# MLP input norm split per column quarter, with relu-squared evacuation partly moved to ScalarE

A Trainium2 kernel in Tile, reviewed for correctness before it was run.

## The reference

~~~python
import math
import jax
import jax.numpy as jnp
from jax import lax
import numpy as np
D_MODEL = 1024
BATCH = 1
SEQ = 1024
DEPTH = 1
DEC_BATCH = 1
DEC_SEQ = 64
PAST_LEN = 512
CHUNK = 64
Q_BLOCK = 128
D_MIX = D_MODEL
D_ATTN = D_MIX // 2
D_SSM = D_MIX - D_ATTN
N_HEADS = 8
QK_NOPE = 64
QK_ROPE = 32
V_DIM = D_ATTN // N_HEADS
KV_LORA = 256
Q_LORA = 768
ROPE_THETA = 10000.0
SSM_GROUP = 16
N_SSM_GROUPS = D_SSM // SSM_GROUP
SSM_STATE = 64
D_FF = 4 * D_MODEL
D_IN = Q_LORA + KV_LORA + QK_ROPE + D_SSM
SPLITS = (Q_LORA, Q_LORA + KV_LORA, Q_LORA + KV_LORA + QK_ROPE)
SOFTMAX_SCALE = (QK_NOPE + QK_ROPE) ** -0.5
EPS = 1e-6
NEG_INF = -1e30
kernel_name = "hybrid_mla_s5_streaming_step"
def rmsnorm(x, g):
    xf = x.astype(jnp.float32)
    y = xf * lax.rsqrt(jnp.mean(xf * xf, axis=-1, keepdims=True) + EPS)
    return (y * g.astype(jnp.float32)).astype(x.dtype)
def apply_rope(x, pos):
    rdim = x.shape[-1]
    half = rdim // 2
    inv_freq = ROPE_THETA ** (-(jnp.arange(half, dtype=jnp.float32) * 2.0) / rdim)
    ang = pos.astype(jnp.float32)[:, None] * inv_freq[None, :]
    cos = jnp.cos(ang)[None, :, None, :]
    sin = jnp.sin(ang)[None, :, None, :]
    xf = x.astype(jnp.float32)
    x1, x2 = xf[..., :half], xf[..., half:]
    return jnp.concatenate([x1 * cos - x2 * sin, x1 * sin + x2 * cos], axis=-1).astype(x.dtype)
def chunk_attention(q, k, v, q_pos, k_pos):
    s = jnp.einsum("bqhd,bkhd->bhqk", q, k, preferred_element_type=jnp.float32) * SOFTMAX_SCALE
    visible = (k_pos[None, :] // CHUNK) <= (q_pos[:, None] // CHUNK)
    s = jnp.where(visible[None, None], s, NEG_INF)
    p = jax.nn.softmax(s, axis=-1)
    return jnp.einsum("bhqk,bkhd->bqhd", p.astype(v.dtype), v)
def mla_attention(q, k, v, q_pos, k_pos):
    bsz, t = q.shape[0], q.shape[1]
    if t <= Q_BLOCK:
        return chunk_attention(q, k, v, q_pos, k_pos)
    nb = t // Q_BLOCK
    qb = q.reshape(bsz, nb, Q_BLOCK, N_HEADS, q.shape[-1]).transpose(1, 0, 2, 3, 4)
    pb = q_pos.reshape(nb, Q_BLOCK)
    ob = lax.map(lambda args: chunk_attention(args[0], k, v, args[1], k_pos), (qb, pb))
    return ob.transpose(1, 0, 2, 3, 4).reshape(bsz, t, N_HEADS, V_DIM)
def s5_discretize(a_re, a_im, log_step):
    dt = jnp.exp(log_step.astype(jnp.float32))[:, None]
    lr, li = a_re.astype(jnp.float32), a_im.astype(jnp.float32)
    mag = jnp.exp(lr * dt)
    lb_re, lb_im = mag * jnp.cos(li * dt), mag * jnp.sin(li * dt)
    nr, ni = lb_re - 1.0, lb_im
    den = lr * lr + li * li
    coef_re = (nr * lr + ni * li) / den
    coef_im = (ni * lr - nr * li) / den
    return lb_re, lb_im, coef_re, coef_im
def _ssm_combine(e1, e2):
    a1r, a1i, b1r, b1i = e1
    a2r, a2i, b2r, b2i = e2
    return (a1r * a2r - a1i * a2i,
            a1r * a2i + a1i * a2r,
            a2r * b1r - a2i * b1i + b2r,
            a2r * b1i + a2i * b1r + b2i)
def s5_mixer(u, h0_re, h0_im, a_re, a_im, log_step, b_re, b_im, c_re, c_im, d_skip, w_glu):
    bsz, t, _ = u.shape
    f32 = jnp.float32
    lb_re, lb_im, coef_re, coef_im = s5_discretize(a_re, a_im, log_step)
    uf = u.astype(f32).reshape(bsz, t, N_SSM_GROUPS, SSM_GROUP)
    bu_re = jnp.einsum("btgp,gnp->btgn", uf, b_re.astype(f32))
    bu_im = jnp.einsum("btgp,gnp->btgn", uf, b_im.astype(f32))
    x_re = coef_re * bu_re - coef_im * bu_im
    x_im = coef_re * bu_im + coef_im * bu_re
    h0r, h0i = h0_re.astype(f32), h0_im.astype(f32)
    x_re = x_re.at[:, 0].add(lb_re * h0r - lb_im * h0i)
    x_im = x_im.at[:, 0].add(lb_re * h0i + lb_im * h0r)
    shape = (1, t, N_SSM_GROUPS, SSM_STATE)
    a_r = jnp.broadcast_to(lb_re, shape)
    a_i = jnp.broadcast_to(lb_im, shape)
    _, _, h_re, h_im = lax.associative_scan(_ssm_combine, (a_r, a_i, x_re, x_im), axis=1)
    y = (jnp.einsum("btgn,gpn->btgp", h_re, c_re.astype(f32))
         - jnp.einsum("btgn,gpn->btgp", h_im, c_im.astype(f32))
         + d_skip.astype(f32).reshape(N_SSM_GROUPS, SSM_GROUP) * uf)
    y = jax.nn.gelu(y.reshape(bsz, t, D_SSM))
    y = y * jax.nn.sigmoid(y @ w_glu.astype(f32))
    return y.astype(u.dtype), h_re[:, -1].astype(h0_re.dtype), h_im[:, -1].astype(h0_im.dtype)
def hybrid_layer(x, pos, past_latent, past_k_rope, past_pos, h0_re, h0_im,
                 g_mix, w_in, g_q_a, w_q_up, g_kv_a, w_kv_up, a_re, a_im, log_step,
                 b_re, b_im, c_re, c_im, d_skip, w_glu, g_attn_out, g_ssm_out, w_out,
                 g_mlp, w_up, w_down):
    bsz, t, _ = x.shape
    xn = rmsnorm(x, g_mix)
    c_q, c_kv, k_pe, u = jnp.split(xn @ w_in, SPLITS, axis=-1)
    q = (rmsnorm(c_q, g_q_a) @ w_q_up).reshape(bsz, t, N_HEADS, QK_NOPE + QK_ROPE)
    q = jnp.concatenate([q[..., :QK_NOPE], apply_rope(q[..., QK_NOPE:], pos)], axis=-1)
    latent = rmsnorm(c_kv, g_kv_a)
    k_rope = apply_rope(k_pe[:, :, None, :], pos)[:, :, 0, :]
    if past_latent is None:
        all_latent, all_k_rope, k_pos = latent, k_rope, pos
    else:
        all_latent = jnp.concatenate([past_latent, latent], axis=1)
        all_k_rope = jnp.concatenate([past_k_rope, k_rope], axis=1)
        k_pos = jnp.concatenate([past_pos, pos], axis=0)
    tk = all_latent.shape[1]
    kv = (all_latent @ w_kv_up).reshape(bsz, tk, N_HEADS, QK_NOPE + V_DIM)
    k = jnp.concatenate(
        [kv[..., :QK_NOPE], jnp.broadcast_to(all_k_rope[:, :, None, :], (bsz, tk, N_HEADS, QK_ROPE))],
        axis=-1)
    v = kv[..., QK_NOPE:]
    attn = mla_attention(q, k, v, pos, k_pos).reshape(bsz, t, D_ATTN)
    ssm, h_re, h_im = s5_mixer(u, h0_re, h0_im, a_re, a_im, log_step,
                               b_re, b_im, c_re, c_im, d_skip, w_glu)
    mixed = jnp.concatenate([rmsnorm(attn, g_attn_out), rmsnorm(ssm, g_ssm_out)], axis=-1) @ w_out
    h = x + mixed
    hn = rmsnorm(h, g_mlp)
    h = h + jnp.square(jax.nn.relu(hn @ w_up)) @ w_down
    return h, latent, k_rope, h_re, h_im
def setup_inputs(seed: int = 0) -> dict:
    key = jax.random.key(seed)
    ks = jax.random.split(key, 32)
    f32 = jnp.float32
    nrm = lambda k, shape, scale: jax.random.normal(k, shape, f32) * scale
    gain = lambda k, shape: 1.0 + 0.01 * jax.random.normal(k, shape, f32)
    L, G, N, P = DEPTH, N_SSM_GROUPS, SSM_STATE, SSM_GROUP
    n_idx = jnp.arange(N, dtype=f32)
    a_re = -0.5 + 0.01 * jax.random.normal(ks[6], (L, G, N), f32)
    a_im = math.pi * n_idx[None, None, :] + 0.01 * jax.random.normal(ks[7], (L, G, N), f32)
    log_step = jax.random.uniform(ks[8], (L, G), f32, math.log(1e-3), math.log(1e-1))
    return {
        "x_prompt": nrm(ks[0], (BATCH, SEQ, D_MODEL), 1.0),
        "x_sample": nrm(ks[1], (DEC_BATCH, DEC_SEQ, D_MODEL), 1.0),
        "cache_kv_latent": nrm(ks[2], (L, DEC_BATCH, PAST_LEN, KV_LORA), 1.0),
        "cache_k_rope": nrm(ks[3], (L, DEC_BATCH, PAST_LEN, QK_ROPE), 1.0),
        "state_ssm_re": nrm(ks[4], (L, DEC_BATCH, G, N), 0.5),
        "state_ssm_im": nrm(ks[5], (L, DEC_BATCH, G, N), 0.5),
        "g_mix": gain(ks[9], (L, D_MODEL)),
        "w_in": nrm(ks[10], (L, D_MODEL, D_IN), D_MODEL ** -0.5),
        "g_q_a": gain(ks[11], (L, Q_LORA)),
        "w_q_up": nrm(ks[12], (L, Q_LORA, N_HEADS * (QK_NOPE + QK_ROPE)), Q_LORA ** -0.5),
        "g_kv_a": gain(ks[13], (L, KV_LORA)),
        "w_kv_up": nrm(ks[14], (L, KV_LORA, N_HEADS * (QK_NOPE + V_DIM)), KV_LORA ** -0.5),
        "a_re": a_re,
        "a_im": a_im,
        "log_step": log_step,
        "b_re": nrm(ks[15], (L, G, N, P), (2 * P) ** -0.5),
        "b_im": nrm(ks[16], (L, G, N, P), (2 * P) ** -0.5),
        "c_re": nrm(ks[17], (L, G, P, N), N ** -0.5),
        "c_im": nrm(ks[18], (L, G, P, N), N ** -0.5),
        "d_skip": nrm(ks[19], (L, D_SSM), 1.0),
        "w_glu": nrm(ks[20], (L, D_SSM, D_SSM), D_SSM ** -0.5),
        "g_attn_out": gain(ks[21], (L, D_ATTN)),
        "g_ssm_out": gain(ks[22], (L, D_SSM)),
        "w_out": nrm(ks[23], (L, D_MIX, D_MODEL), D_MIX ** -0.5),
        "g_mlp": gain(ks[24], (L, D_MODEL)),
        "w_up": nrm(ks[25], (L, D_MODEL, D_FF), D_MODEL ** -0.5),
        "w_down": nrm(ks[26], (L, D_FF, D_MODEL), D_FF ** -0.5),
        "g_final": gain(ks[27], (D_MODEL,)),
    }
def reference(x_prompt, x_sample, cache_kv_latent, cache_k_rope, state_ssm_re, state_ssm_im,
              g_mix, w_in, g_q_a, w_q_up, g_kv_a, w_kv_up, a_re, a_im, log_step,
              b_re, b_im, c_re, c_im, d_skip, w_glu, g_attn_out, g_ssm_out, w_out,
              g_mlp, w_up, w_down, g_final):
    layer_weights = (g_mix, w_in, g_q_a, w_q_up, g_kv_a, w_kv_up, a_re, a_im, log_step,
                     b_re, b_im, c_re, c_im, d_skip, w_glu, g_attn_out, g_ssm_out, w_out,
                     g_mlp, w_up, w_down)
    def trunk(x, pos, past_latent, past_k_rope, past_pos, h0_re, h0_im):
        lat_out, kr_out, hr_out, hi_out = [], [], [], []
        for layer in range(DEPTH):
            w_l = [w[layer] for w in layer_weights]
            x, lat, kr, hr, hi = hybrid_layer(
                x, pos,
                None if past_latent is None else past_latent[layer],
                None if past_k_rope is None else past_k_rope[layer],
                past_pos, h0_re[layer], h0_im[layer], *w_l)
            lat_out.append(lat)
            kr_out.append(kr)
            hr_out.append(hr)
            hi_out.append(hi)
        return (rmsnorm(x, g_final), jnp.stack(lat_out), jnp.stack(kr_out),
                jnp.stack(hr_out), jnp.stack(hi_out))
    bp, tp = x_prompt.shape[0], x_prompt.shape[1]
    pos_p = jnp.arange(tp, dtype=jnp.int32)
    h0p = jnp.zeros((DEPTH, bp, N_SSM_GROUPS, SSM_STATE), state_ssm_re.dtype)
    y_prompt, lat_p, kr_p, hr_p, hi_p = trunk(x_prompt, pos_p, None, None, None, h0p, h0p)
    past = cache_kv_latent.shape[2]
    ts = x_sample.shape[1]
    past_pos = jnp.arange(past, dtype=jnp.int32)
    pos_s = past + jnp.arange(ts, dtype=jnp.int32)
    y_sample, lat_s, kr_s, hr_s, hi_s = trunk(x_sample, pos_s, cache_kv_latent, cache_k_rope,
                                              past_pos, state_ssm_re, state_ssm_im)
    return (y_prompt, y_sample, lat_p, kr_p, hr_p, hi_p, lat_s, kr_s, hr_s, hi_s)
_first_inputs = setup_inputs
def setup_inputs(seed=0):
    import zlib
    import numpy as np
    out = dict(_first_inputs(seed))
    spreads = {}
    factors = {'g_mix': 5.486,
     'g_q_a': 8.0,
     'g_kv_a': 5.315,
     'a_re': 47.245,
     'g_attn_out': 200.0,
     'g_ssm_out': 200.0,
     'g_mlp': 181.703,
     'g_final': 200.0}
    for name, (base, spread) in spreads.items():
        noise = np.random.default_rng([zlib.crc32(name.encode()), seed]).standard_normal(out[name].shape)
        drawn = base * np.exp(spread * noise) if base else spread * noise
        out[name] = jnp.asarray(drawn.astype(out[name].dtype))
    for name, factor in factors.items():
        out[name] = (out[name] * factor).astype(out[name].dtype)
    return out
_narrow_inputs = setup_inputs
def setup_inputs(seed=0):
    out = dict(_narrow_inputs(seed))
    wider = {'g_attn_out': 8.05, 'g_ssm_out': 7.57, 'g_mlp': 5.5, 'g_final': 7.03}
    for name, times in wider.items():
        mean = out[name].mean()
        out[name] = (mean + times * (out[name] - mean)).astype(out[name].dtype)
    return out
_drawn_inputs = setup_inputs
def setup_inputs(seed=0):
    import zlib
    import numpy as np
    out = dict(_drawn_inputs(seed))
    spreads = {}
    factors = {}
    for name, (base, spread) in spreads.items():
        noise = np.random.default_rng([zlib.crc32(name.encode()), seed]).standard_normal(out[name].shape)
        drawn = base * np.exp(spread * noise) if base else spread * noise
        out[name] = jnp.asarray(drawn.astype(out[name].dtype))
    for name, factor in factors.items():
        out[name] = (out[name] * factor).astype(out[name].dtype)
    return out
~~~

## The kernel before

This version passed the check below.

Parts that the change does not touch are left out, as marked.

~~~python
import math
from contextlib import ExitStack
import numpy as np
import concourse.bass as bass
import concourse.tile as tile
from concourse import mybir
from concourse._compat import with_exitstack
F32 = mybir.dt.float32
F32R = mybir.dt.float32r
I32 = mybir.dt.int32
AF = mybir.ActivationFunctionType
ALU = mybir.AluOpType
PSUM = bass.MemoryType.PSUM
NT = 1088
NP = 1024
NPAGE = 15
NW = 2
CH = [(0, 384), (384, 384), (768, 320)]
EPS = 1e-6
SCALE = 96.0 ** -0.5
MAGIC = 12582912.0
TWO_PI = 2.0 * math.pi
@with_exitstack
def tile_hybrid_step(ctx: ExitStack, tc: tile.TileContext, I: dict, O: dict):
    nc = tc.nc
    act, dve, pool, pe = nc.scalar, nc.vector, nc.gpsimd, nc.tensor
    const = ctx.enter_context(tc.tile_pool(name="const", bufs=1))
    pages = ctx.enter_context(tc.tile_pool(name="pages", bufs=NPAGE))
    pp_ = ExitStack()
    psum = pp_.enter_context(tc.tile_pool(name="psum", bufs=4, space=PSUM))
    def pg(shape, name, dt=F32):
        return pages.tile(shape, dt, tag="pg", name=name)
    ps1 = psum
    def psb(name):
        return ps1.tile([128, 512], F32, tag="b", name=name)
    def psa(name):
        return ps1.tile([128, 2, 512], F32, tag="a", name=name, bufs=2)
# ... lines 38 to 41 left out
    ident = const.tile([128, 128], F32, name="ident")
    gains = const.tile([128, 40], F32, name="gains")
# ... lines 44 to 46 left out
    ones = const.tile([128, 1], F32, name="ones")
    pool.memset(ones, 1.0)
    hpi = const.tile([128, 1], F32, name="hpi")
    act.activation(hpi, ones, AF.Copy, scale=math.pi / 2)
    kr = const.tile([128, 9, 32], F32, name="kr")
    rs = const.tile([128, 9, 8], F32, name="rs")
    negm = const.tile([128, 9, 8], F32, name="negm")
    qsc = const.tile([128, 9], F32, name="qsc")
    qsn = const.tile([128, 9], F32, name="qsn")
    def tok_tiles(c0, n):
        return [(i, min(128, NT - 128 * i)) for i in range(c0 // 128, (c0 + n + 127) // 128)]
    def col_sums(ps, sq, c0, n, base=0):
        for i, m in tok_tiles(c0, n):
            pe.matmul(ps[:m, i:i + 1], lhsT=sq[:, 128 * i - base:128 * i - base + m], rhs=ones, start=True, stop=True)
    def rsqrt_col(out, ps, dim, tmp, pre=None, eps=EPS):
        v, t = tmp
        if pre is None:
# ... lines 64 to 71 left out
        dve.scalar_tensor_tensor(out, t, 1.5, out, op0=ALU.add, op1=ALU.mult)
    def rows_from(dst, col, c0, n, name):
        ps = psb(name)
        for i, m in tok_tiles(c0, n):
            pe.transpose(ps[:, 128 * i - c0:128 * i - c0 + m], col[:m, i:i + 1].to_broadcast([m, 128]), ident[:m, :m])
        act.copy(dst, ps[:, :n])
    def split_w(raw, w, src, he, le):
        hi, lo = w[:, 0], w[:, 1]
        nc.sync.dma_start(raw, src)
# ... lines 81 to 86 left out
    ph1 = pa.enter_context(tc.tile_pool(name="ph1", bufs=1))
    pt_ = ExitStack()
    ph1t = pt_.enter_context(tc.tile_pool(name="ph1t", bufs=1))
    ps_ = ExitStack()
    phs = ps_.enter_context(tc.tile_pool(name="phs", bufs=1, side="right"))
    def st(shape, name, dt=F32):
        return ph1.tile(shape, dt, tag="st", name=name, bufs=4)
    def raw1(shape, name):
        return ph1.tile(shape, F32, tag="raw", name=name, bufs=2)
    def load_split(src, ncol, name, he="a", le="d"):
        w = ph1.tile([128, 2, ncol], F32R, tag="w", name=name, bufs=NW)
        split_w(raw1([128, ncol], name + "r"), w, src, he, le)
        return w[:, 0], w[:, 1]
    kcs = ph1t.tile([128, 9, 2, 16], F32, name="kcs")
    rcol = ph1.tile([128, 10], F32, name="rcol")
    rc2 = ph1.tile([128, 10], F32, name="rc2")
    ctmp = [ph1.tile([128, 10], F32, name=f"ctmp{j}") for j in range(2)]
# ... lines 104 to 150 left out
    sq_q = const.tile([128, NT], F32, name="sq_q", tag="sqc")
    cq = [None] * 3
    def cq_evac(mt, ci, ps):
# ... lines 154 to 157 left out
        else:
            s_ = ph1t.tile([128, 384], F32, name=f"sqq{mt}_{ci}", tag="sqt", bufs=2)
# ... lines 160 to 167 left out
    U = [None, None]
    a0, a1 = psa("pq0"), psa("pq1")
    acc = [a0[:, 0], a0[:, 1], psb("pq0b")]
    NF = 4
# ... lines 172 to 184 left out
    for kt in range(8):
# ... lines 186 to 193 left out
        if kt == 0:
            w = ph1.tile([128, 2, 1024], F32R, tag="w", name="wa0", bufs=NW)
# ... lines 196 to 216 left out
    xs_ = ph1.tile([128, 2, 8, 128], F32R, tag="w", name="xs_", bufs=NW)
# ... lines 218 to 238 left out
    WP = 3
# ... lines 240 to 246 left out
    EO = '2301'
# ... lines 248 to 257 left out
    sp = phs.tile([128, 608], F32, name="sp")
# ... lines 259 to 265 left out
    iot = phs.tile([128, 272], F32, name="iot")
    nc.sync.dma_start(iot, I["iot"])
    fins = ph1t.tile([128, 2, 16, 2, 2], F32, name="fins")
    Wraw = [phs.tile([128, 2, 4, 32], F32, name=f"Wraw{j}") for j in range(2)]
    Hraw = [phs.tile([128, 2, 5, 32], F32, name=f"Hraw{j}") for j in range(2)]
    Tm = [phs.tile([128, 2, 128], F32R, name=f"Tm{j}") for j in range(2)]
    cnt = [0]
    def small(tag=None):
        cnt[0] += 1
        return phs.tile([128, 16], F32, name=f"sm{cnt[0]}", tag=tag or f"sm{cnt[0]}")
    def tt(out, a, b, op):
        dve.tensor_tensor(out, a, b, op=op)
    def ts2(out, a, s1, s2, o1, o2):
        dve.tensor_scalar(out, a, s1, s2, op0=o1, op1=o2)
    def stt(out, a, s, b, o1, o2):
        dve.scalar_tensor_tensor(out, a, s, b, op0=o1, op1=o2)
    def exp_small(y):
# ... lines 283 to 293 left out
        ei = phs.tile([128, 16], I32, name=f"ei{cnt[0]}", tag="ei")
# ... lines 295 to 321 left out
    pw = ph1t.tile([128, 4, 16, 5], F32, name="pw")
    pwr = phs.tile([128, 3, 16, 4], F32, name="pwr")
# ... lines 324 to 337 left out
    P = lambda k: (pw[:, 0, :, k], pw[:, 1, :, k])
# ... lines 339 to 369 left out
    Bb = phs.tile([128, 2, 16, 16], F32, name="Bb")
# ... lines 371 to 384 left out
    AB = 'x'
    def ssm_pair(p):
        Wr, Hr, T = Wraw[p % 2], Hraw[p % 2], Tm[p % 2]
        Up = U[p // 8][:, p % 8]
        pr = phs.tile([128, 4, 5, 16], F32, name=f"pr{p}", tag="pr")
# ... lines 390 to 424 left out
        tab = phs.tile([128, 3, 272], F32, name=f"tab{p}", tag="tab")
        rt = phs.tile([128, 272], F32, name=f"rt{p}", tag="rt")
# ... lines 427 to 429 left out
        A, B = wk[:, 0], wk[:, 1]
# ... lines 431 to 443 left out
        V = psa(f"V{p}")
# ... lines 445 to 469 left out
        Y = psb(f"Y{p}")
# ... lines 471 to 498 left out
    rx2 = ph1.tile([128, 10], F32, name="rx2")
    rc3 = ph1.tile([128, 10], F32, name="rc3")
# ... lines 501 to 523 left out
    SPM = 7
# ... lines 525 to 574 left out
    def stats_kv():
        pskv = psb("pskv")
        for ci, (c0, n) in enumerate(CH):
            s2 = ph1t.tile([128, 384], F32, name=f"s2{ci}", tag="sqt", bufs=2)
            s3 = ph1t.tile([128, 384], F32, name=f"s3{ci}", tag="sqt", bufs=2)
# ... lines 580 to 586 left out
    def latent(ci):
        c0, n = CH[ci]
        skv = ph1t.tile([128, 384], F32, name=f"skv{ci}", tag="sqt", bufs=2)
# ... lines 590 to 597 left out
    LM = 2
    EV = 2
# ... lines 600 to 606 left out
    YO = [8, 0, 1, 2, 3, 4, 5, 6, 7]
    def y_out(j):
        yT[j] = pg([128, 2, NT], f"yT{j}")
        for i in YO:
            yk = ph1t.tile([128, 8, 32], F32, name=f"yk{j}_{i}", tag="sqt", bufs=2)
            if i < 8:
                dve.transpose(yk, U[j][:, :, 32 * i:32 * i + 32])
            else:
                us = ph1t.tile([128, 8, 32], F32, name=f"uso{j}", tag="sqt", bufs=2)
# ... lines 616 to 633 left out
    YE = 2
# ... lines 635 to 668 left out
    QK = st([128, 1088], "QK", F32R)
# ... lines 670 to 688 left out
    def rotated_sample(ta):
# ... lines 690 to 692 left out
        X = raw1([64, 256], "qrx")
# ... lines 694 to 709 left out
    vn = ph1.tile([64, 4, 2, 128], F32R, name="vn")
# ... lines 711 to 735 left out
    fo = ph1t.tile([128, 2, 16, 2], F32, name="fo", tag="sqt", bufs=2)
    ft = ph1t.tile([128, 4, 16, 2], F32, name="ft", tag="sqt", bufs=2)
# ... lines 738 to 751 left out
    phq = pq_.enter_context(tc.tile_pool(name="phq", bufs=1, side="right"))
    kT_h = phq.tile([128, 2, NP], F32R, name="kT_h")
    kT_l = phq.tile([128, 2, NP], F32R, name="kT_l")
    mrow = phq.tile([128, 256], F32R, name="mrow")
# ... lines 756 to 798 left out
    SQ = st([128, 4, 128], "SQ", F32R)
    kn = [SQ[:, :, 64 * r:64 * r + 64] for r in range(2)]
    qsd = const.tile([128, 2, 4, 128], F32R, name="qsd", tag="sqc")
# ... lines 802 to 813 left out
    aS = const.tile([128, 4, 64], F32, name="aS")
    def head_rows(h):
        if h % 2 == 0:
            return slice(0, 64), 64, slice(0, 96)
        return slice(64, 128), 32, slice(0, 128)
    def load_v(src, nj, name, h, rows=128, dst=None, j0=0):
        if VHP and rows == 128 and nj == 8:
            (pool if VHP == 1 else dve).tensor_copy(dst[:rows, j0:j0 + nj, 0:64], src)
# ... lines 822 to 825 left out
    NMP = 0; STP = 1; VHP = 2
# ... lines 827 to 856 left out
    KR = QK[:, 0:576].rearrange("p (a c) -> p a c", a=2)
    QR = QK[:, 576:1088].rearrange("p (h c) -> p h c", h=8)
    act.copy(KR[0:64], ckr)
    lo_sub(dve, KR[64:96], ckr[0:32], f(KR[0:32]))
    def sample_pair(mt):
        S = psa(f"Ss{mt}")
# ... lines 863 to 881 left out
        PT = [st([128, 5, 128], f"PTs{x}{mt}", F32R) for x in "hl"]
# ... lines 883 to 901 left out
        o = ph1.tile([128, 128], F32, name=f"os{mt}", tag="os", bufs=2)
# ... lines 903 to 911 left out
    HW = 0; HN = 2; H0 = 8
# ... lines 913 to 941 left out
    def early_queries():
        pt_.close()
        phr = pr_.enter_context(tc.tile_pool(name="phr", bufs=1, side="right"))
        qT_h[0] = phr.tile([128, NP], F32R, name="qT_h0")
        qT_l[0] = phr.tile([128, NP], F32R, name="qT_l0")
# ... lines 947 to 958 left out
    vc = [pg([128, 2, 4, 2, 128], "vc0", F32R), ph1.tile([128, 2, 4, 2, 128], F32R, name="vc1", tag="w", bufs=NW)]
# ... lines 960 to 995 left out
    ph2 = pb.enter_context(tc.tile_pool(name="ph2", bufs=1))
    aT = [pg([128, 2, NT], "aT0"), None]
    early = {}
    ORD = [0, 1, 6, 7, 2, 3, 4, 5]
    SB = []
    items = [(h, i) for h in range(8) for i in ORD]
    NBS = [max(ORD[2 * j + 1], ORD[2 * j + 5]) + 1 for j in range(2)]
    def p2(shape, dt, name, tag, bufs):
        if tag in early:
            return early.pop(tag)
        return ph2.tile(shape, dt, name=name, tag=tag, bufs=bufs)
# ... lines 1007 to 1009 left out
    for z, x in ((qT_h, "h"), (qT_l, "l")):
        z[1] = ph2.tile([128, NP], F32R, name=f"qT_{x}1")
# ... lines 1012 to 1026 left out
    def scores(h, i):
        _, _, rk = head_rows(h)
        b = h % 2
        W = 128 * (i + 1)
        S = psb(f"S{h}_{i}")[:, None, :] if i in SB else psa(f"S{h}_{i}")
# ... lines 1032 to 1072 left out
    rinv = const.tile([128, 8, 8], F32, name="rinv")
    sq_a = const.tile([128, NT], F32, name="sq_a", tag="sqc")
# ... lines 1075 to 1104 left out
    LAG = 3
    pend = []
    glu_in = []
    def glu_load():
        for j in range(2):
# ... lines 1110 to 1115 left out
            split_w(p2([128, NP], F32, f"wgr{j}", "P", 3), w, I["w_glu"][j], "a", "p")
            glu_in.append((h_, l_, w))
            yield
    def back(n):
# ... lines 1120 to 1126 left out
        transposes(h, i, Pt, *PTs[h, i // 2])
        ready.append((h, i))
    def flush():
        for g in list(later):
# ... lines 1131 to 1134 left out
        while ready:
# ... lines 1136 to 1138 left out
            if h % 2 == 1 and i == ORD[7]:
                later.append(norm_pair(h // 2))
    ready, later = [], []
    GS, GM = 48, 1
    for n, (h, i) in enumerate(items):
# ... lines 1144 to 1155 left out
        Pt, ex = scores(h, i)
        pend.append((h, i, Pt))
        if len(pend) > LAG:
            back(n)
# ... lines 1160 to 1166 left out
    pb.close()
    pr_.close()
    pq_.close()
    pc = ExitStack()
    ph3 = pc.enter_context(tc.tile_pool(name="ph3", bufs=1))
    def rq(shape, name, dt=F32):
        return ph3.tile(shape, dt, name=name, tag="rq", bufs=6)
    def t384(name):
        return rq([128, 512], name)
    def wr4(shape, name, dt=F32):
        return ph3.tile(shape, dt, name=name, tag="wr", bufs=4)
    def wo4(shape, name, dt=F32):
        return ph3.tile(shape, dt, name=name, tag="wo", bufs=6)
    def load3(src, name, kind, he="a", le="p"):
        if kind == "p":
            w = pg([128, 2, 1024], name, F32R)
            split_w(wo4([128, 1024], name + "r"), w, src, he, le)
            return [w[:, x] for x in range(2)]
        w = [(wr4 if kind == "w" else wo4)([128, 1024], f"{name}{x}", F32R) for x in "hl"]
        raw = wo4([128, 1024], name + "r")
        nc.sync.dma_start(raw, src)
        (act.copy if he == "a" else dve.tensor_copy)(w[0], raw)
        lo_sub(dve if le == "d" else pool, w[1], raw, f(w[0]))
        return w
    cth = ph3.tile([128, 10], F32, name="cth")
    sq_s = rq([128, NT], "sq_s")
    def col_rsqrt(ps, dim, eps=EPS):
        v, o = ps[:, 0:9], cth[:, 0:9]
        dve.tensor_scalar(v, v, 1.0 / dim, eps, op0=ALU.mult, op1=ALU.add)
        act.activation(o, v, AF.Sqrt)
        dve.reciprocal(o, o)
        dve.tensor_tensor(v, v, o, op=ALU.mult)
        stt(v, v, -0.5, o, ALU.mult, ALU.mult)
        stt(o, v, 1.5, o, ALU.add, ALU.mult)
    def norm_sums(name, sq):
        ps = psb(name)
        dve.memset(ps[:, 8:9], 1.0)
        col_sums(ps, sq, 0, NT)
        return ps
    def glu(mt, ci, beside):
# ... lines 1207 to 1209 left out
        for kt in range(4):
            col = 512 * (mt % 2) + 128 * kt
            lh, ll = w[:, 0, col:col + 128], w[:, 1, col:col + 128]
            rh, rl = (glu_in[kt // 2][x][:, kt % 2, c0:c0 + n] for x in range(2))
            pe.matmul(ps[:, :n], lhsT=lh, rhs=rh, start=(kt == 0), stop=False)
# ... lines 1215 to 1222 left out
        y_ = yT[mt // 2][:, mt % 2, c0:c0 + n]
        stt(y_, sg[:, :n], 1.0, y_, ALU.add, ALU.mult)
        def square():
            if mt == 0:
                act.activation(sq_s[:, c0:c0 + n], y_, AF.Square)
            else:
                act.activation(sg[:, :n], y_, AF.Square)
                pool.tensor_tensor(sq_s[:, c0:c0 + n], sq_s[:, c0:c0 + n], sg[:, :n], op=ALU.add)
        glu_last.append(square)
    glu_last = []
    NHE = dict(pra='2', prs='x')
    NLE = dict(pra='012', prs='13')
    def normed(src, gain, rows, hi, lo, name):
        for ci, (c0, n) in enumerate(CH):
            rows_from(rows[:, c0:c0 + n], cth, c0, n, f"{name}{ci}")
            yield
        for ci, (c0, n) in enumerate(CH):
            for kt in range(4):
                z = src[kt // 2][:, kt % 2, c0:c0 + n]
                stt(z, z, gain[:, kt:kt + 1], rows[:, c0:c0 + n], ALU.mult, ALU.mult)
                hh_ = hi[kt // 2][:, kt % 2, c0:c0 + n]
                if str(kt) in NHE[name]:
# ... lines 1245 to 1249 left out
    WHE, WLE = '02', '2357'
# ... lines 1251 to 1256 left out
    NH, NC = NT // 2, NT // 4
    hp = [[pg([128, 8, NC], f"hp{c}{t}") for t in range(2)] for c in range(2)]
    def norm_a():
        for _ in range(3):
# ... lines 1261 to 1264 left out
        yield
        rows = [psa(f"pra{j}") for j in range(2)]
        for ci, (c0, n) in enumerate(CH):
            for i, m in tok_tiles(c0, n):
                pe.transpose(rows[ci // 2][:, ci % 2, 128 * i - c0:128 * i - c0 + m],
                             cth[:m, i:i + 1].to_broadcast([m, 128]), ident[:m, :m])
        yield
        for ci, (c0, n) in enumerate(CH):
            for kt in range(4):
                z = aT[kt // 2][:, kt % 2, c0:c0 + n]
                stt(z, z, g_at[:, kt:kt + 1], rows[ci // 2][:, ci % 2, :n], ALU.mult, ALU.mult)
                hh_, ll_ = (x[kt // 2][:, kt % 2, c0:c0 + n] for x in (ah, al))
                if kt > 1:
# ... lines 1278 to 1283 left out
    def hp_load(c, t):
        c0 = NH * t + NC * c
        nc.scalar.dma_start(hp[c][t], I["x"][:, :, c0:c0 + NC].rearrange("k p c -> p k c"))
    with tc.manual_schedule():
        na = norm_a()
# ... lines 1289 to 1298 left out
        for c, t in ((1, 0), (1, 1)):
            hp_load(c, t)
    sh = [pg([128, 2, NT], f"sh{j}", F32R) for j in range(2)]
    sl = [pg([128, 2, NT], f"sl{j}", F32R) for j in range(2)]
    live = []
    def pump(n=1):
        for _ in range(n):
            for g in list(live):
                try:
                    next(g)
                except StopIteration:
                    live.remove(g)
    def wo_part(w, zh, zl_, c, t, mp):
        c0 = NH * t + NC * c
        ps = psa(f"pw{c}{t}_{mp}")
        for k in range(2):
            m_ = slice(128 * (2 * mp + k), 128 * (2 * mp + k) + 128)
            o = ps[:, k, :NC]
            for kt in range(4):
# ... lines 1318 to 1320 left out
                pe.matmul(o, lhsT=w[kt][1][:, m_], rhs=rh, start=False, stop=(kt == 3))
        o = hp[c][t][:, 2 * mp:2 * mp + 2]
        dve.tensor_tensor(o, ps[:, :, :NC], o, op=ALU.add)
        pump()
    parts = [(c, t) for c in range(2) for t in range(2)]
    order = [(c, t, mp) for mp in range(4) for c, t in parts]
    wo_part(wo, ah, al, *order[0])
    pp_.close()
    psum = ctx.enter_context(tc.tile_pool(name="psum2", bufs=4, space=PSUM))
    dram = ctx.enter_context(tc.tile_pool(name="spill", bufs=1, space=bass.MemoryType.DRAM))
    def psa(name):
        return psum.tile([128, 2, 512], F32, tag="a", name=name)
    def psb(name):
        return psa(name)[:, 0]
    def rows_from(dst, col, c0, n, name):
        ps = psb(name)
        for i, m in tok_tiles(c0, n):
            pe.transpose(ps[:, 128 * i - c0:128 * i - c0 + m], col[:m, i:i + 1].to_broadcast([m, 128]), ident[:m, :m])
        act.copy(dst, ps[:, :n])
    def ssm_norm():
        col_rsqrt(norm_sums("psn_s", sq_s), 512, 4 * EPS)
        yield
        yield
        yield from normed(yT, g_ss, sq_s, sh, sl, "prs")
        wo2.extend(wo_load(4 + kt) for kt in range(4))
    wo2 = []
    for c, t, mp in order[1:2]:
        wo_part(wo, ah, al, c, t, mp)
    live.append(ssm_norm())
    for c, t, mp in order[2:]:
        wo_part(wo, ah, al, c, t, mp)
    while live:
        pump()
    SEQ = "XYXYXZX"
    GO = [1, 2, 3, 4, 5, 6, 7, 0]
    SETS = [(0, 1), *((n,) for n in range(2, 16)), (0, 1), *((16 + 2 * g + jp,) for g in GO for jp in range(2))]
    def w_stream():
# ... lines 1358 to 1364 left out
        for j, ns in enumerate(SETS):
            load(j)
            ss = [ph3.tile([128, 512], F32, name=f"ws{j}_{n}", tag="ws", bufs=2) for n in ns]
            for i in range(7):
                for n, raw, s_ in zip(ns, raws[j], ss):
                    a11, a12, a21, a22 = (raw[q % 2][:, q // 2] for q in range(4))
                    src = s_
                    if i == 0:
                        src = a11
                    elif i == 1:
                        dve.tensor_tensor(s_, a21, a22, op=ALU.add)
                    elif i == 2:
                        dve.tensor_tensor(s_, s_, a11, op=ALU.subtract)
                    elif i == 3:
                        dve.tensor_tensor(s_, a12, s_, op=ALU.subtract)
                    elif i == 4:
                        dve.tensor_tensor(a21, a11, a21, op=ALU.subtract)
# ... lines 1382 to 1384 left out
                    if i == 6 and j == len(SETS) - 1:
                        w = const.tile([128, 2, 512], F32R, name=f"wl{j}_{i}", tag="sqc")
# ... lines 1387 to 1391 left out
                    if i == (2 if len(ns) == 1 else 4) and n == ns[-1] and len(SETS[min(j + 1, len(SETS) - 1)]) == 1:
                        load(j + 1)
                    yield w
            del raws[j]
    wst = w_stream()
    ahead = []
    def w_next():
        w = ahead.pop(0)
        ahead.extend([x for x in [next(wst, None)] if x is not None])
        return w
    hs = dram.tile([128, 8, NT], F32, name="hs")
    rd = [dram.tile([2, 128, 7, NH], F32, name=f"rd{g}") for g in range(8)]
    TT = 68
    col = [ph3.tile([128, 8], F32, name=f"col{j}") for j in range(4)]
    Hop = [[], []]
    def sums(sq, name):
        ps = psb(name + "s")
        for t in range(2):
            for j in range(4):
                pe.matmul(ps[:TT, 4 * t + j:4 * t + j + 1], lhsT=sq[:, t, TT * j:TT * j + TT], rhs=ones,
                          start=True, stop=True)
        return ps
    def inv_rows(ps, name):
        rsqrt_col(col[0][:TT], ps[:TT, 0:8], 1024, [t[:TT] for t in col[1:3]])
        yield
        pr_ = psa(name + "r")
        for t in range(2):
            for j in range(4):
                pe.transpose(pr_[:, t, TT * j:TT * j + TT], col[0][:TT, 4 * t + j:4 * t + j + 1].to_broadcast([TT, 128]),
                             ident[:TT, :TT])
        rows = rq([128, 2, NC], name + "rows")
        act.copy(rows, pr_[:, :, :NC])
        return rows
    nsq = []
    def norm_sq(c, t, mp, part):
        if mp == 1:
            part[c, t] = rq([128, 4, NC], f"ns{c}{t}a")
            act.activation(part[c, t], hp[c][t][:, 0:4], AF.Square)
        elif mp == 3:
            s1, s2 = part[c, t], rq([128, 4, NC], f"ns{c}{t}b")
            act.activation(s2, hp[c][t][:, 4:8], AF.Square)
            e = dve if t else pool
            e.tensor_tensor(s1, s1, s2, op=ALU.add)
            e.tensor_tensor(s1[:, 0:2], s1[:, 0:2], s1[:, 2:4], op=ALU.add)
            e.tensor_tensor(nsq[c][:, t], s1[:, 0], s1[:, 1], op=ALU.add)
            c0 = NH * t + NC * c
            nc.sync.dma_start(hs[:, :, c0:c0 + NC], hp[c][t])
    def mlp_norm(c):
        sq = nsq[c]
        rows = yield from inv_rows(sums(sq, f"n{c}"), f"n{c}")
        yield
        def quarter(k, t):
            for kt in range(4 * k, 4 * k + 4):
                z = hp[c][t][:, kt]
                stt(z, z, g_ml[:, kt:kt + 1], rows[:, t], ALU.mult, ALU.mult)
            return hp[c][t][:, 4 * k:4 * k + 4]
        def operand(src, le):
            h = pg([128, 2, 4, NC], f"ho{c}_{len(Hop[c])}", F32R)
            act.copy(h[:, 0], src)
            lo_sub(le, h[:, 1], src, f(h[:, 0]))
            Hop[c].append(h)
        b11 = quarter(0, 0)
        operand(b11, dve)
        yield
        b12 = quarter(0, 1)
        t1 = rq([128, 4, NC], f"nt1{c}")
        dve.tensor_tensor(t1, b12, b11, op=ALU.subtract)
        operand(t1, dve)
        yield
        b22 = quarter(1, 1)
        t2 = rq([128, 4, NC], f"nt2{c}")
        dve.tensor_tensor(t2, b22, t1, op=ALU.subtract)
        operand(t2, dve)
        yield
        t3 = rq([128, 4, NC], f"nt3{c}")
        dve.tensor_tensor(t3, b22, b12, op=ALU.subtract)
        operand(b22, dve)
        yield
        operand(t3, dve)
        yield
        b21 = quarter(1, 0)
        operand(b21, dve)
        yield
        dve.tensor_tensor(t2, b21, t2, op=ALU.subtract)
        operand(t2, dve)
    def three(o, l, r, first, last):
        (lh, ll), (rh, rl) = l, r
        pe.matmul(o, lhsT=lh, rhs=rh, start=first, stop=False, skip_group_check=True)
        pe.matmul(o, lhsT=lh, rhs=rl, start=False, stop=False, skip_group_check=True)
        pe.matmul(o, lhsT=ll, rhs=rh, start=False, stop=last, skip_group_check=True)
    def up_product(w, o, i, c, first):
        for kt in range(4):
            l = [w[:, x, 128 * kt:128 * kt + 128] for x in range(2)]
            r = [Hop[c][i][:, x, kt] for x in range(2)]
            three(o, l, r, first and kt == 0, kt == 3)
    def relu2(z):
        stt(z, z, 0.0, z, ALU.max, ALU.mult)
    def up_evac(i, o, z):
        if i in (0, 1, 2):
            act.copy(z(*((0, 0), (1, 1), (1, 0))[i]), o)
        elif i in (3, 4, 5):
            z = z(*((1, 0), (1, 1), (0, 0))[i - 3])
            dve.tensor_tensor(z, o, z, op=ALU.add)
            relu2(z)
        else:
            z = z(0, 1)
            act.activation(z, o, AF.Relu)
            stt(z, o, 0.0, z, ALU.max, ALU.mult)
    def up_sums(b, parts):
        g, k = b // 2, b % 2
        rc, re = rq([128, 2, NH], f"rc{b}"), rq([128, 2, NH], f"re{b}")
        out = rd[g][k]
        for cs, (b11, b21, b12, b22) in parts:
            c_, e_ = rc[:, :, cs], re[:, :, cs]
            dve.tensor_tensor(c_[:, 0], b12, b11, op=ALU.subtract)
            dve.tensor_tensor(c_[:, 1], b22, c_[:, 0], op=ALU.subtract)
            dve.tensor_tensor(e_[:, 0], b22, b12, op=ALU.subtract)
            dve.tensor_tensor(e_[:, 1], b21, c_[:, 1], op=ALU.subtract)
            for n, z in ((0, b11), (5, b21), (3, b22)):
                nc.sync.dma_start(out[:, n, cs], z)
            yield
        nc.sync.dma_start(out[:, 1:3], rc)
        nc.sync.dma_start(out[:, 4:7:2], re)
    for _ in range(4):
        ahead.append(next(wst))
    part = {}
    for c in range(2):
        nsq.append(rq([128, 2, NC], f"nsq{c}"))
        for t in range(2):
            for mp in range(4):
                wo_part(wo2, sh, sl, c, t, mp)
                norm_sq(c, t, mp, part)
        live.append(mlp_norm(c))
    Top, rrs = {}, {}
    def rr_load(n):
        for m in range(rr_n[0], min(n + 1, 56)):
            g, i = divmod(m, 7)
            rrs[m] = rq([128, 2, NH], f"rr{g}_{i}")
            nc.sync.dma_start(rrs[m], rd[GO[g]][:, :, i].rearrange("k p c -> p k c"))
            rr_n[0] = m + 1
    rr_n = [0]
    def t_stream():
        for g in range(8):
            Top[g] = []
            for i in range(7):
                rr_load(7 * g + i + 1)
                z = rrs.pop(7 * g + i)
                h = pg([128, 2, 2, NH], f"to{g}_{i}", F32R)
                act.copy(h[:, 0], z)
                lo_sub(dve, h[:, 1], z, f(h[:, 0]))
                Top[g].append(h)
                yield
    tst = t_stream()
    hold = pg([128, 2, 2, 2, NC], "hold")
    def up_pair(c):
        rt = [hold[:, s_] if c == 0 else rq([128, 2, 2, NC], f"rb{s_}") for s_ in range(2)]
        made = {}
        for i, x in enumerate(SEQ):
            first = x not in made
            if first:
                made[x] = psa(f"{x}p{c}")
            for s_ in range(2):
                w = w_next()
                while len(Hop[c]) <= i:
                    pump()
                o = made[x][:, s_, :NC]
                up_product(w, o, i, c, first)
                up_evac(i, o, lambda k, q: rt[s_][:, k, q])
            pump()
            if c == 1 and 1 <= i < 5:
                next(tst)
        return rt
    def up_set(b):
        rt = [rq([128, 2, NH], f"r{x}{b}") for x in "ab"]
        made = {}
        for i, x in enumerate(SEQ):
            w = w_next()
            first = x not in made
            if first:
                made[x] = psa(f"{x}{b}")
            for c in range(2):
                while len(Hop[c]) <= i:
                    pump()
                up_product(w, made[x][:, c, :NC], i, c, first)
            up_evac(i, made[x][:, :, :NC], lambda k, q: rt[k][:, q].rearrange("p (c n) -> p c n", c=2))
            pump()
        for _ in up_sums(b, [(slice(0, NH), [t[:, q] for t in rt for q in range(2)])]):
            pass
    up_pair(0)
    for b in range(2, 16):
        up_set(b)
    rt = up_pair(1)
    def pair_sums():
        for s_ in range(2):
            yield from up_sums(s_, [(c_, [t[:, k, q] for k in range(2) for q in range(2)])
                                    for c_, t in ((slice(0, NC), hold[:, s_]), (slice(NC, NH), rt[s_]))])
            yield
    live.append(pair_sums())
    q4 = [[pg([128, 4, NH], f"q{k}{t}") for t in range(2)] for k in range(2)]
    begun = set()
    def residual(k, t, h):
        z = rq([128, 2, NH], f"rs{k}{t}{h}")
        j = 4 * k + 2 * h
        nc.sync.dma_start(z, hs[:, j:j + 2, NH * t:NH * t + NH])
# ... lines 1596 to 1602 left out
    TAKE = [[(0, 0)], [(1, 1)], [(0, 1)], [(0, 1)], [(1, 1)], [(0, 0)], [(1, 0)]]
# ... lines 1604 to 1611 left out
    for g in range(8):
        for jp in range(2):
            if g == 7 and jp == 1:
                break
            made = {}
            for i, x in enumerate(SEQ):
                w = w_next()
                while g == 0 and jp == 0 and len(Top[0]) < min(7, i + 2):
                    next(tst)
                for jl in range(2):
                    first = (x, jl) not in made
                    if first:
                        made[x, jl] = psa(f"d{x}{g}{jp}{jl}")
                    o = made[x, jl]
                    for c in range(2):
                        dn_product(w, o[:, c, :NC], g, i, jl, c, first)
# ... lines 1628 to 1632 left out
                pump()
    while live:
        pump()
    ws = [w_next() for _ in range(7)]
    sqp = rq([128, 2, 2, NC], "sqp")
    rows = rq([128, 2, 2, NC], "frows")
    made = [{}, {}]
    fs = {}
    def chunk(k, t, c, m):
        return q4[k][t][:, m, NC * c:NC * c + NC]
    def products(i, c, jls=(0, 1)):
        x = SEQ[i]
        if x not in made[c]:
            made[c][x] = psa(f"d{x}7{c}")
        for jl in jls:
            dn_product(ws[i], made[c][x][:, jl, :NC], 7, i, jl, c, i == SEQ.index(x))
    def take(i, c, jls=slice(0, 2)):
        (k, t), = TAKE[i]
        z = chunk(k, t, c, slice(2 + jls.start, 2 + jls.stop))
        dve.tensor_tensor(z, made[c][SEQ[i]][:, jls, :NC], z, op=ALU.add)
    def early(c, t):
        z = rq([128, 2, 2, NC], f"fp{c}{t}")
        for k in range(2):
            act.activation(z[:, k], chunk(k, t, c, slice(0, 2)), AF.Square)
        pool.tensor_tensor(z[:, 0], z[:, 0], z[:, 1], op=ALU.add)
        pool.tensor_tensor(sqp[:, c, t], z[:, 0, 0], z[:, 0, 1], op=ALU.add)
    def square_f(c, t, k, js=slice(0, 2)):
        if (c, t, k) not in fs:
            fs[c, t, k] = wr4([128, 2, NC], f"fs{c}{t}{k}")
        act.activation(fs[c, t, k][:, js], chunk(k, t, c, slice(2 + js.start, 2 + js.stop)), AF.Square)
    def gain_f(c, t, k, h):
        for m in (2 * h, 2 * h + 1):
# ... lines 1665 to 1673 left out
    def col_sum(o, z):
        for j in range(4):
            pe.matmul(o[:TT, j:j + 1], lhsT=z[:, TT * j:TT * j + TT], rhs=ones, start=True, stop=True)
    def norm_f(ps, t):
        v, o = ps[:TT, t, NC:NC + 4], col[t][:TT, 0:4]
        dve.tensor_scalar(v, v, 1.0 / 1024, EPS, op0=ALU.mult, op1=ALU.add)
        act.activation(o, v, AF.Sqrt)
        yield
        dve.reciprocal(o, o)
        dve.tensor_tensor(v, v, o, op=ALU.mult)
        stt(v, v, -0.5, o, ALU.mult, ALU.mult)
        stt(o, v, 1.5, o, ALU.add, ALU.mult)
    def total(ps, t):
        dve.tensor_reduce(ps[:TT, t, NC:NC + 4], ps[:TT, t, NC + 8:NC + 20].rearrange("p (n j) -> p j n", j=4),
                          axis=mybir.AxisListType.X, op=ALU.add)
    def rows_f(ps, bank, t=None):
        t = bank if t is None else t
        for j in range(4):
            pe.transpose(ps[:, bank, TT * j:TT * j + TT], col[t][:TT, j:j + 1].to_broadcast([TT, 128]), ident[:TT, :TT])
    def out_f(c, t, k, h, e):
        (nc.scalar if e else nc.sync).dma_start(O["y"][:, 4 * k + 2 * h:4 * k + 2 * h + 2, NH * t + NC * c:NH * t + NC * c + NC],
                                                chunk(k, t, c, slice(2 * h, 2 * h + 2)))
    def mul_pool(c, t, k, h):
        z = chunk(k, t, c, slice(2 * h, 2 * h + 2))
        pool.tensor_tensor(z, z, rows[:, c, t][:, None, :].to_broadcast([128, 2, NC]), op=ALU.mult)
        out_f(c, t, k, h, 0)
    def mul_dve(ps, c, t, k, m):
        z = chunk(k, t, c, m)
        stt(z, z, g_fi[:, 4 * k + m:4 * k + m + 1], ps[:, t, :NC], ALU.mult, ALU.mult)
    KH = [(k, h) for h in range(2) for k in range(2)]
    with tc.manual_schedule():
# ... lines 1705 to 1733 left out
        take(0, 1)
        fin = psa("fin")
        col_sum(fin[:, 1, NC:], fs[0, 1, 0][:, 0])
        n01 = norm_f(fin, 1)
# ... lines 1738 to 1744 left out
        products(2, 1, (0,))
        zps = made[0]["Z"]
        col_sum(zps[:, 0, NC:], fs[0, 0, 0][:, 0])
        n00 = norm_f(zps, 0)
# ... lines 1749 to 1751 left out
        rows_f(fin, 1)
        act.copy(rows[:, 0, 1], fin[:, 1, :NC])
        for k, h in KH[:2]:
            mul_pool(0, 1, k, h)
# ... lines 1756 to 1774 left out
        for j in range(2):
            take(4, 1, slice(j, j + 1))
            square_f(1, 1, 1, slice(j, j + 1))
            mul_next(1)
        ps = made[1]["Y"]
        products(5, 1)
        zps = made[1]["Z"]
        for j in range(2):
            take(5, 1, slice(j, j + 1))
# ... lines 1784 to 1787 left out
        products(6, 1, (0,))
        sums = ps[:, 1, NC + 8:]
        col_sum(sums, sqp[:, 1, 1])
        for j in range(2):
            col_sum(sums[:, 4 + 4 * j:], fs[1, 1, 1][:, j])
        total(ps, 1)
        n11 = norm_f(ps, 1)
# ... lines 1795 to 1799 left out
        for j in range(2):
            take(6, 1, slice(j, j + 1))
            square_f(1, 0, 1, slice(j, j + 1))
        sums = zps[:, 0, NC + 8:]
        col_sum(sums, sqp[:, 1, 0])
        rows_f(fin, 1)
        rows_f(fin, 0, 1)
        for j in range(2):
            col_sum(sums[:, 4 + 4 * j:], fs[1, 0, 1][:, j])
        act.copy(rows[:, 1, 1], fin[:, 0, :NC])
        for k in range(2):
            mul_pool(1, 1, k, 0)
# ... lines 1812 to 1822 left out
        out_f(1, 1, 1, 1, 0)
        act.copy(rows[:, 1, 0], ps[:, 1, :NC])
        mul_pool(1, 0, 0, 0)
        for k, h in KH[1:]:
# ... lines 1827 to 1838 left out
def _constants(perm):
# ... lines 1840 to 1848 left out
    qcs = np.stack([np.tile(cos.T, (8, 1)), np.tile(sin.T, (8, 1))], 1)
# ... lines 1850 to 1852 left out
    iot = np.concatenate([np.arange(256), np.arange(16)]).astype(f4)
    return {"ident": np.eye(128, dtype=f4), "kcs": kcs, "qcs": qcs, "mrow": mrow,
            "iot": np.broadcast_to(iot, (128, 272))}
def _layout(i):
# ... lines 1857 to 1864 left out
    d["xs"] = xs.reshape(128, 8, 128)
    col = lambda v: v.reshape(-1, 128).T
    d["gains"] = np.concatenate([col(a[k].reshape(-1)) for k in
                                 ("g_mix", "g_q_a", "g_kv_a", "g_attn_out", "g_ssm_out", "g_mlp", "g_final")], 1)
# ... lines 1869 to 1889 left out
    dsk = np.tile(a["d_skip"][0].reshape(16, 32).T, (4, 1))
# ... lines 1891 to 1896 left out
_OUTS = {"y": (128, 8, NT), "lat": (128, 2, NT), "kr": (128, 9, 32), "fin": (128, 2, 16, 2)}
def _build(nc, shapes):
    I = {k: nc.dram_tensor(f"in_{k}_dram", s, F32, kind="ExternalInput").ap() for k, s in shapes.items()}
    O = {k: nc.dram_tensor(f"out_{k}_dram", s, F32, kind="ExternalOutput").ap() for k, s in _OUTS.items()}
# ... lines 1901 to 1922 left out
~~~

## The change

The MLP norm used to run once per column half `c`, after both of its token halves were finished. It now runs once per `(c, t)`, queued by `norm_sq` as soon as that quarter's residual sum is complete, so statistics, row broadcast and Strassen operand preparation overlap the remaining `wo_part` matmuls. The square sums and row factors live in two shared tiles, `nsq` and `rows`. While VectorE prepares operands, `up_pair(0)` and `up_set(2)` do relu-squared on ScalarE.

~~~diff
--- before.py
+++ after.py
@@ -1403,78 +1403,76 @@
     rd = [dram.tile([2, 128, 7, NH], F32, name=f"rd{g}") for g in range(8)]
     TT = 68
     col = [ph3.tile([128, 8], F32, name=f"col{j}") for j in range(4)]
     Hop = [[], []]
-    def sums(sq, name):
-        ps = psb(name + "s")
-        for t in range(2):
-            for j in range(4):
-                pe.matmul(ps[:TT, 4 * t + j:4 * t + j + 1], lhsT=sq[:, t, TT * j:TT * j + TT], rhs=ones,
-                          start=True, stop=True)
-        return ps
-    def inv_rows(ps, name):
-        rsqrt_col(col[0][:TT], ps[:TT, 0:8], 1024, [t[:TT] for t in col[1:3]])
-        yield
-        pr_ = psa(name + "r")
-        for t in range(2):
-            for j in range(4):
-                pe.transpose(pr_[:, t, TT * j:TT * j + TT], col[0][:TT, 4 * t + j:4 * t + j + 1].to_broadcast([TT, 128]),
-                             ident[:TT, :TT])
-        rows = rq([128, 2, NC], name + "rows")
-        act.copy(rows, pr_[:, :, :NC])
-        return rows
-    nsq = []
     def norm_sq(c, t, mp, part):
         if mp == 1:
             part[c, t] = rq([128, 4, NC], f"ns{c}{t}a")
             act.activation(part[c, t], hp[c][t][:, 0:4], AF.Square)
         elif mp == 3:
             s1, s2 = part[c, t], rq([128, 4, NC], f"ns{c}{t}b")
             act.activation(s2, hp[c][t][:, 4:8], AF.Square)
-            e = dve if t else pool
+            e = pool if (c, t) == (1, 0) else dve
             e.tensor_tensor(s1, s1, s2, op=ALU.add)
             e.tensor_tensor(s1[:, 0:2], s1[:, 0:2], s1[:, 2:4], op=ALU.add)
-            e.tensor_tensor(nsq[c][:, t], s1[:, 0], s1[:, 1], op=ALU.add)
+            e.tensor_tensor(nsq[:, c, t], s1[:, 0], s1[:, 1], op=ALU.add)
             c0 = NH * t + NC * c
             nc.sync.dma_start(hs[:, :, c0:c0 + NC], hp[c][t])
-    def mlp_norm(c):
-        sq = nsq[c]
-        rows = yield from inv_rows(sums(sq, f"n{c}"), f"n{c}")
-        yield
-        def quarter(k, t):
+            live.append(mlp_norm(c, t))
+    def mlp_norm(c, t):
+        yield
+        ps = psb(f"n{c}{t}s")
+        for j in range(4):
+            pe.matmul(ps[:TT, j:j + 1], lhsT=nsq[:, c, t, TT * j:TT * j + TT], rhs=ones, start=True, stop=True)
+        v, o = ps[:TT, 0:4], col[c][:TT, 4 * t:4 * t + 4]
+        dve.tensor_scalar(v, v, 1.0 / 1024, EPS, op0=ALU.mult, op1=ALU.add)
+        act.activation(o, v, AF.Sqrt)
+        dve.reciprocal(o, o)
+        dve.tensor_tensor(v, v, o, op=ALU.mult)
+        stt(v, v, -0.5, o, ALU.mult, ALU.mult)
+        stt(o, v, 1.5, o, ALU.add, ALU.mult)
+        yield
+        pr_ = psb(f"n{c}{t}r")
+        for j in range(4):
+            pe.transpose(pr_[:, TT * j:TT * j + TT], col[c][:TT, 4 * t + j:4 * t + j + 1].to_broadcast([TT, 128]),
+                         ident[:TT, :TT])
+        act.copy(rows[:, c, t], pr_[:, :NC])
+        yield
+        def quarter(k):
             for kt in range(4 * k, 4 * k + 4):
                 z = hp[c][t][:, kt]
-                stt(z, z, g_ml[:, kt:kt + 1], rows[:, t], ALU.mult, ALU.mult)
-            return hp[c][t][:, 4 * k:4 * k + 4]
-        def operand(src, le):
+                stt(z, z, g_ml[:, kt:kt + 1], rows[:, c, t], ALU.mult, ALU.mult)
+        def operand(src):
             h = pg([128, 2, 4, NC], f"ho{c}_{len(Hop[c])}", F32R)
             act.copy(h[:, 0], src)
-            lo_sub(le, h[:, 1], src, f(h[:, 0]))
+            lo_sub(dve, h[:, 1], src, f(h[:, 0]))
             Hop[c].append(h)
-        b11 = quarter(0, 0)
-        operand(b11, dve)
-        yield
-        b12 = quarter(0, 1)
+        (b11, b21), (b12, b22) = [[hp[c][x][:, 4 * k:4 * k + 4] for k in range(2)] for x in range(2)]
+        quarter(0)
+        if t == 0:
+            operand(b11)
+            yield
+            quarter(1)
+            return
         t1 = rq([128, 4, NC], f"nt1{c}")
         dve.tensor_tensor(t1, b12, b11, op=ALU.subtract)
-        operand(t1, dve)
-        yield
-        b22 = quarter(1, 1)
+        operand(t1)
+        yield
+        quarter(1)
         t2 = rq([128, 4, NC], f"nt2{c}")
         dve.tensor_tensor(t2, b22, t1, op=ALU.subtract)
-        operand(t2, dve)
+        operand(t2)
         yield
         t3 = rq([128, 4, NC], f"nt3{c}")
         dve.tensor_tensor(t3, b22, b12, op=ALU.subtract)
-        operand(b22, dve)
-        yield
-        operand(t3, dve)
-        yield
-        b21 = quarter(1, 0)
-        operand(b21, dve)
+        operand(b22)
+        yield
+        operand(t3)
+        yield
+        operand(b21)
         yield
         dve.tensor_tensor(t2, b21, t2, op=ALU.subtract)
-        operand(t2, dve)
+        operand(t2)
     def three(o, l, r, first, last):
         (lh, ll), (rh, rl) = l, r
         pe.matmul(o, lhsT=lh, rhs=rh, start=first, stop=False, skip_group_check=True)
         pe.matmul(o, lhsT=lh, rhs=rl, start=False, stop=False, skip_group_check=True)
@@ -1483,21 +1481,28 @@
         for kt in range(4):
             l = [w[:, x, 128 * kt:128 * kt + 128] for x in range(2)]
             r = [Hop[c][i][:, x, kt] for x in range(2)]
             three(o, l, r, first and kt == 0, kt == 3)
-    def relu2(z):
-        stt(z, z, 0.0, z, ALU.max, ALU.mult)
-    def up_evac(i, o, z):
+    def relu2(z, on_act):
+        if on_act:
+            act.activation(z, z, AF.Relu)
+            act.activation(z, z, AF.Square)
+        else:
+            stt(z, z, 0.0, z, ALU.max, ALU.mult)
+    def up_evac(i, o, z, on_act):
         if i in (0, 1, 2):
             act.copy(z(*((0, 0), (1, 1), (1, 0))[i]), o)
         elif i in (3, 4, 5):
             z = z(*((1, 0), (1, 1), (0, 0))[i - 3])
             dve.tensor_tensor(z, o, z, op=ALU.add)
-            relu2(z)
+            relu2(z, on_act)
         else:
             z = z(0, 1)
             act.activation(z, o, AF.Relu)
-            stt(z, o, 0.0, z, ALU.max, ALU.mult)
+            if on_act:
+                act.activation(z, z, AF.Square)
+            else:
+                stt(z, o, 0.0, z, ALU.max, ALU.mult)
     def up_sums(b, parts):
         g, k = b // 2, b % 2
         rc, re = rq([128, 2, NH], f"rc{b}"), rq([128, 2, NH], f"re{b}")
         out = rd[g][k]
@@ -1514,15 +1519,13 @@
         nc.sync.dma_start(out[:, 4:7:2], re)
     for _ in range(4):
         ahead.append(next(wst))
     part = {}
-    for c in range(2):
-        nsq.append(rq([128, 2, NC], f"nsq{c}"))
-        for t in range(2):
-            for mp in range(4):
-                wo_part(wo2, sh, sl, c, t, mp)
-                norm_sq(c, t, mp, part)
-        live.append(mlp_norm(c))
+    nsq, rows = (rq([128, 2, 2, NC], x) for x in ("nsq", "nrows"))
+    for c, t in parts:
+        for mp in range(4):
+            wo_part(wo2, sh, sl, c, t, mp)
+            norm_sq(c, t, mp, part)
     Top, rrs = {}, {}
     def rr_load(n):
         for m in range(rr_n[0], min(n + 1, 56)):
             g, i = divmod(m, 7)
@@ -1555,9 +1558,9 @@
                 while len(Hop[c]) <= i:
                     pump()
                 o = made[x][:, s_, :NC]
                 up_product(w, o, i, c, first)
-                up_evac(i, o, lambda k, q: rt[s_][:, k, q])
+                up_evac(i, o, lambda k, q: rt[s_][:, k, q], c == 0)
             pump()
             if c == 1 and 1 <= i < 5:
                 next(tst)
         return rt
@@ -1572,9 +1575,9 @@
             for c in range(2):
                 while len(Hop[c]) <= i:
                     pump()
                 up_product(w, made[x][:, c, :NC], i, c, first)
-            up_evac(i, made[x][:, :, :NC], lambda k, q: rt[k][:, q].rearrange("p (c n) -> p c n", c=2))
+            up_evac(i, made[x][:, :, :NC], lambda k, q: rt[k][:, q].rearrange("p (c n) -> p c n", c=2), b == 2)
             pump()
         for _ in up_sums(b, [(slice(0, NH), [t[:, q] for t in rt for q in range(2)])]):
             pass
     up_pair(0)
~~~

## The check

The check is the build for the chip, then a run in the instruction-level simulator with its race detector on. The run must end, and the outputs must be finite and agree with the reference within bounds. The ways it can end:

A. it passes
B. a data race: two accesses to the same memory (SBUF, PSUM or DRAM) that nothing orders, a PSUM bank conflict among them
C. a semaphore race: a wait that different increments can meet, or an increment or clear that is not ordered with a wait and can change what the wait sees
D. deadlock or hang: instructions wait on each other for ever, whether the build finds the cycle, the simulator stops, or the run times out
E. NaN or inf turns up in an output or on the way
F. wrong values: finite, but they differ from the reference by more than the check allows
G. a read of memory that was never written or still holds another tile's data, or an access out of bounds
H. the build refuses the kernel: no space, an operand or instruction that the hardware rules do not allow, or a check of the builder such as low-precision accumulation
I. the chip stops the program with an error

## The review, before the run

**Operand order (highest value risk).** `up_product` indexes `Hop[c][i]`, so the two generators per `c` must append in the old order.
- `wo_part` pumps once, and `norm_sq` appends the generator after that pump.
- `mlp_norm(0,0)` gets four pumps during the (0,1) parts: start, stats, rows, then `quarter(0)` with `operand(b11)`. Its fifth pump, at (1,0) mp0, runs `quarter(1)` and returns.
- `mlp_norm(0,1)` starts on that same pump. It makes t1 at (1,0) mp3, then t2, b22, t3 and b21 over (1,1) mp0 to mp3, and the last operand after `up_pair(0)` step 0.
- For `c = 1`, b11 comes at (1,1) mp3, t1 to t3 at `up_pair(0)` steps 3 to 6, and the last two in `up_set(2)` steps 0 and 1.
- The order stays b11, t1, t2, b22, t3, b21, b21−t2. b11 and b21 are normalised before the `t == 1` generator reads them. `pump` walks `live` in order.
- The unpacking `(b11, b21), (b12, b22)` matches the old `quarter(k, t)` views.

**"rq" slots (6).**
- First writes run ns00a, ns00b, nsq, ns01a, nrows, ns01b, ns10a, nt10, ns10b, nt20, nt30, ns11a, ns11b, nt11, nt21, nt31, ra2, rb2.
- `nsq` and `nrows` are long-lived. In the tight stretch nt10, nt20, nt30 and ns11a join them, which makes six.
- ns11b then needs nt10 back. That requires only the t1 operand copy and `t2 = b22 - t1`, neither of which needs ns11b.
- Later, ra2 can take the slot of `nrows`, whose last reader is `quarter(1)` of (1,1). No cycle.
- The largest shape is still 1088 floats, so the tag does not grow.

**Pages (15).**
- At the end of the wo2 loop there are at most four hp, four sh/sl, six Hop[0] and one Hop[1] page. hp[0][1] can already be released after b22 and t3.
- Any wo2 weights held in pages would only delay operands, because the `wo_part` calls do not depend on Hop.
- Later sh/sl go. Seven Hop[0], `hold`, six Hop[1] and hp[1][0] make exactly 15. The last Hop[1] operand takes the slot of hp[1][0], whose final reads are b21 and `t2 = b21 - t2`. This is the same end count as before.

**PSUM.**
- psum2 has four two-bank slots. In `up_pair(0)` X, Y, n11s and n11r take four. Z then waits for Y, n11s or n11r; the n11 tiles drain into `col` and the already allocated `rows`. No cycle.
- Stats columns 0:4 on 68 partitions are all written before `v` is read.

**Ordering.**
- Tile orders the accesses to `nsq`, `rows`, `col` and `hp`.
- The spill `nc.sync.dma_start(hs[...], hp[c][t])` is traced before the in-place gain, so write-after-read covers it.
- Pool sums only quarter (1,0), in SBUF.

**Uninitialised reads.** Each `rows[:, c, t]` gets all 4·68 = 272 columns, and only written quarters of `nsq` are read.

**Python scope.**
- `rows` is now a closure variable and is later rebound to `frows`, but only after `while live: pump()` has emptied the generators.
- `pr_`, `ps`, `v` and `o` are local to `mlp_norm`.
- The removed `sums` and `inv_rows` have no visible caller left. Both visible `up_evac` callers pass the new argument.

**Numerics.**
- The inline Newton step is `o·(1.5 − 0.5·v·o²)` with dim 1024 and EPS, the same form as `norm_f`.
- Relu then Square equals `max(z,0)·z`. At step 6, Square of `Relu(o)` equals the former product.
- The Trainium skill's "PSUM — Partial Sum Buffer" page lets ScalarE and VectorE read and write fp32 PSUM, which is all the chain uses.

**Least trust:** the interlocked rq and page slots from (1,1) mp0 to `up_set(2)`. They work out, with pages exactly full.

A 0.88, B 0.02, C 0.01, D 0.04, E 0.01, F 0.02, G 0.01, H 0.01, I 0.00

Forecast: A

## The result

The version passed the check. It also gave the right result on a Trainium2 chip.

## Which parts matter

Each of these was run through the same check:

- the change without its part at lines 1407 to 1425 (from `def sums(sq, name):`) of the kernel before: passed the check

## Why

The result confirms the whole version. The only partial run kept the old lines from `def sums(sq, name):` on, and it passed too. Once `nsq` is rebound and `mlp_norm` rewritten, no visible line calls those helpers, so deleting them is harmless. That run does not test the reordering itself. What follows is read from the code.

**Operand order.** `up_product` takes `Hop[c][i]` by position, so two generators must fill one list in the old order. `norm_sq` queues a generator after `wo_part` has pumped.
- `mlp_norm(0, 0)` gets four pumps in the (0,1) parts and appends b11 on the last.
- At (1,0) mp0 it runs `quarter(1)` and returns. On that pump `mlp_norm(0, 1)` takes its first step, and it appends t1 three pumps later.
- The second column follows the same spacing and finishes in `up_set(2)`.

b11 and b21 are therefore normalised before the second generator reads them. Had the `t == 1` generator been queued early enough to append first, the products at the swapped positions would pair with the wrong operand: finite wrong values (not run).

**Consumers.** `while len(Hop[c]) <= i: pump()` stays in front of each product. Without it, `up_set(2)` would rely on pump spacing alone, and a shorter schedule would index past the list (not run).

**Spill before gain.** `nc.sync.dma_start(hs[:, :, c0:c0 + NC], hp[c][t])` is traced at mp 3, and the generator queued by `live.append(mlp_norm(c, t))` reaches `quarter(0)` only four pumps later, so Tile sees the in-place gain as a write after that read. A spill traced after the gain would feed normalised data to the residual (not run).

**rq slots.** After the wo2 loop starts, `nsq` and `nrows` are long-lived. With nt10, nt20, nt30 and ns11a the six slots are full. ns11b waits for an earlier holder such as nt10, whose last readers are the t1 operand and `t2 = b22 - t1`. Both come earlier in code and need nothing from ns11b, so no cycle forms.

**Pages.** `hold` is first written in step 0 of `up_pair(0)`, before that step's pump makes the last Hop[0] operand. Counting visible users: hp[0][0], hp[1][0], hp[1][1], four sh/sl, six Hop[0], one Hop[1] and `hold` make 15 of 15. The next operand needs a page from sh/sl, whose last reader is the final `wo_part`, or from hp[0][0], whose last reader is `t2 = b21 - t2`; both readers come earlier in code.

**PSUM.** In `up_pair(0)` X, Y, n11s and n11r can hold all four slots when Z is wanted. The n11 tiles drain into `col[c]` and `rows`, which need no PSUM slot.

In the inline Newton chain `v` is in PSUM and `o` in SBUF, so each VectorE instruction has at most one PSUM tensor input. The Trainium skill's page "PSUM — Partial Sum Buffer" says a second one reads as zeros with no error. By that rule, `v` and `o` may not both be in PSUM.

**Numbers.** `stt(v, v, -0.5, o, ...)` then `stt(o, v, 1.5, o, ...)` is o·(1.5 − 0.5·v·o²). `Relu` then `Square` equals `max(z, 0)·z`. At step 6 the on-ACT branch squares `Relu(o)`, the same product as before.

**Names.** `rows` is a closure variable later rebound to `frows`. The generators that read it have ended by then.

**Not settled.** No run isolates the reorder, the slot margins or the relu move. Page users in left-out lines are not counted. Nothing shows whether the change is faster.

## On a chip

The version gave the right result on a Trainium2 chip, so nothing is left open for that input. In general a simulator pass may leave open the chip's silent rules.

## The review in hindsight

The forecast was right. The deciding step was the pump-by-pump trace ending "The order stays b11, t1, t2, b22, t3, b21, b21−t2", together with the slot counts that found a free predecessor for each waiter.

Two steps were thinner than they look. The numerics line says the page "lets ScalarE and VectorE read and write fp32 PSUM, which is all the chain uses". That covers dtype and access but not the rule of one PSUM tensor input per VectorE instruction. The answer is visible in `v, o = ps[:TT, 0:4], col[c][:TT, 4 * t:4 * t + 4]`: only `v` is in PSUM.

The page count examined the end of the wo2 loop and the final state, but skipped the moment in `up_pair(0)` step 0 when `hold` is written before the last Hop[0] operand. That point is also full, and it also resolves.

## What to carry to other kernels

When one generator that fills a list is split into several, count the pumps from each `append` to each `yield` and confirm that the list still fills in the order its consumers index it. Recount each tag's slots in order of first write, at every tight moment as well as at the end, and check that each waiter's holder is released by work earlier in code. When a scalar chain is rewritten to run in place in PSUM, check that each VectorE instruction keeps at most one PSUM tensor input.
